# A change to a kernel

A Trainium2 kernel in raw Bass. Each change is traced through the code before it is run; then its result is given, and at the end why.

## The inputs

From the reference program:

~~~python
D_MODEL = 1024
BATCH = 1
SEQ = 128
DEPTH = 2
DEC_BATCH = 1
DEC_SEQ = 256
PAST_LEN = 128
GRID_W = 64
N_EVEN = (DEPTH + 1) // 2
N_ODD = DEPTH // 2
EPS = 1e-6
GLA_HEADS = 4
GLA_DK = D_MODEL // 16
GLA_DV = D_MODEL // 8
GLA_RANK = 16
GLA_CHUNK = 64
GLA_GATE_TAU = 16.0
GMLP_GROUPS = 4
GMLP_DIM = D_MODEL // 8
GMLP_CHUNK = 128
ATT_HEADS = 8
ATT_KV_HEADS = 2
HEAD_DIM = D_MODEL // ATT_HEADS
Q_BLOCK = 128
ROPE_THETA = 10000.0
MOE_GROUPS = 4
MOE_PER_GROUP = 8
N_EXPERTS = MOE_GROUPS * MOE_PER_GROUP
MOE_TOPK = 2
D_EXPERT = D_MODEL // 4
GLA_QK_W = GLA_HEADS * GLA_DK
GLA_V_W = GLA_HEADS * GLA_DV
GMLP_W = GMLP_GROUPS * GMLP_DIM
EVEN_SPLITS = (GLA_QK_W, 2 * GLA_QK_W, 2 * GLA_QK_W + GLA_V_W, 2 * GLA_QK_W + 2 * GLA_V_W,
               2 * GLA_QK_W + 2 * GLA_V_W + GLA_RANK, 2 * GLA_QK_W + 2 * GLA_V_W + 2 * GLA_RANK,
               2 * GLA_QK_W + 2 * GLA_V_W + 2 * GLA_RANK + GMLP_W)
EVEN_MIX = GLA_V_W + GMLP_W
ATT_Q_W = ATT_HEADS * HEAD_DIM
~~~

The reference program's inputs, by name, type and shape:

~~~text
x_prompt: float32 [1, 128, 1024]
x_sample: float32 [1, 256, 1024]
state_gla: float32 [1, 1, 2, 4, 64, 128]
cache_k: float32 [1, 1, 128, 2, 128]
cache_v: float32 [1, 1, 128, 2, 128]
c: float32 [1, 1024]
c_ctx: float32 [1024]
w_mod: float32 [2, 1024, 6144]
b_mod: float32 [2, 6144]
norm1_g: float32 [2, 1024]
norm2_g: float32 [2, 1024]
w_in_even: float32 [1, 1024, 2592]
w_gate_up: float32 [1, 2, 16, 256]
b_gate_up: float32 [1, 2, 256]
gla_norm_g: float32 [1, 128]
w_spatial: float32 [1, 4, 128, 128]
b_spatial: float32 [1, 4, 128]
w_out_even: float32 [1, 1024, 1024]
w_in_odd: float32 [1, 1024, 1536]
q_norm_g: float32 [1, 128]
k_norm_g: float32 [1, 128]
w_out_odd: float32 [1, 1024, 1024]
w_router_group: float32 [2, 1024, 4]
b_router_group: float32 [2, 4]
w_router_expert: float32 [2, 1024, 32]
b_router_expert: float32 [2, 32]
w_exp_gate: float32 [2, 32, 1024, 256]
w_exp_up: float32 [2, 32, 1024, 256]
w_exp_down: float32 [2, 32, 256, 1024]
final_norm_g: float32 [1024]
~~~

## The kernel

This version passes the check below. Parts that the changes do not touch are left out, as marked.

~~~python
from contextlib import ExitStack
import numpy as np
import concourse.bass as bass
from concourse import mybir
P = 128
D = 1024
KC = D // P
NB = 3
T = NB * P
EPS = 1e-6
COLS = 512
RING = 6
# ... lines 13 to 16 left out
GROUPS = 4
ATT_HEADS, KV_HEADS, HD = 8, 2, 128
N_EXP, PER_GROUP, MOE_GROUPS = 32, 8, 4
F_EXP = D // 4
PAIRS = N_EXP // 2
SLOTS = 32
HEAVY, LIGHT = 6, 10
PASSES = 2 * HEAVY + LIGHT
MAX_ROUNDS = T // (2 * SLOTS)
# ... lines 26 to 37 left out
def shape_constants():
# ... lines 39 to 58 left out
    return {
        "k_ident": np.eye(P, dtype=np.float32),
        "k_before": (i[:, None] < i[None, :]).astype(np.float32),
        "k_iota": np.broadcast_to(np.arange(PLACES, dtype=np.float32), (P, PLACES)).copy(),
        "k_masks": masks,
        "k_pick": pick,
        "k_rope": rope,
        "k_dest": np.concatenate([np.broadcast_to(1.0 + i[:, None, None] + (T * np.arange(2))[None, :, None] + (P * np.arange(NB))[None, None, :],
                                                  (P, 2, NB)).astype(np.float32).reshape(P, 2 * NB),
                                  np.where((i // SLOTS) % 3 == 0, 0.0, NOWHERE).astype(np.float32)[:, None]], axis=1),
    }
MOD_GROUPS = {
    "front": [(0, 1), (0, 0)],
    "even": [(0, 2)],
    "gate": [(0, 3)],
    "scale": [(0, 4)],
    "norm_1": [(0, 5)],
    "router": [(1, 0)],
    "places": [(1, 1)],
    "norm_2": [(1, 2), (1, 4)],
    "attention": [(1, 3)],
    "norm_3": [(1, 5)],
}
MODS = [m for group in MOD_GROUPS.values() for m in group]
FRONT = len(MOD_GROUPS["front"])
MOD_BANKS = {"even": (4, 4), "gate": (0, 1), "scale": (2, 3), "norm_1": (5, 3), "router": (2, 3), "places": (2, 3), "norm_2": (2, 3),
# ... lines 85 to 91 stand in the diff
    for name, chunks in MOD_GROUPS.items():
        if name == group:
            return range(start, start + len(chunks))
        start += len(chunks)
def group_of(i):
    return next(name for name in MOD_GROUPS if i in mods(name))
def weight_chunks():
    def of(group):
        return [("mod", 2 * i + half) for i in mods(group) for half in range(2)]
    first = of("front") + [("even_in", 0)]
    for step in EVEN_PLAN:
        if step == "part":
            first += of("even")
        elif step in ("v0", "g0", "vg0", "u0"):
            first.append(("even_in", {"v0": 1, "g0": 2, "vg0": 3, "u0": 4}[step]))
    first += of("gate") + of("scale") + [("even_out", n) for n in range(2)] + of("norm_1") + of("router") + of("places")
    second = of("norm_2") + [("odd_in", n) for n in range(3)] + of("attention") + [("odd_out", n) for n in range(2)] + of("norm_3")
# ... lines 109 to 127 left out
def build(nc, d, outs):
    ctx = ExitStack()
    sems = {}
    def S(name):
        if name not in sems:
            sems[name] = ctx.enter_context(nc.semaphore(name))
        return sems[name]
# ... lines 135 to 138 left out
    with ctx:
        ring = sb("ring", RING * 4096)
        x_t = sb("x", NB * D)
        h_t = sb("h", NB * D)
        ht_t = sb("ht", KC * T)
        gs_t = sb("shift_scale", 4 * D)
        gt_t = sb("gate_rows", 2 * D)
        ar = sb("arena", 11264)
        ident = sb("ident", P)
        before = sb("before", P)
# ... lines 149 to 154 left out
        cond_t = sb("cond_silu", KC * 34)
        small = sb("small", 272)
        psum = ctx.enter_context(nc.psum_tensor("psum", [P, 8, 512], F32))
        mod_rows = nc.dram_tensor("mod_rows", (2, 6, 2, D), F32, kind="Internal").ap()
        h_rows = [nc.dram_tensor(f"h_rows_{l}", (T, D), F32, kind="Internal").ap() for l in range(2)]
        X = x_t[:, :].rearrange("p (b n) -> p b n", b=NB)
        H = h_t[:, :].rearrange("p (b n) -> p b n", b=NB)
        HT = ht_t[:, :].rearrange("p (b k t) -> p b k t", b=NB, k=KC)
        GS = gs_t[:, :].rearrange("p (a s n) -> p a s n", a=2, s=2)
        GT = gt_t[:, :].rearrange("p (s n) -> p s n", s=2)
        RC = ring[:, :].rearrange("p (r k n) -> p r k n", r=RING, k=KC)
        RG = ring[:, :].rearrange("p (r e k n) -> p r e k n", r=RING, e=2, k=KC)
        RD = ring[:, :].rearrange("p (r e k n) -> p r e k n", r=RING, e=2, k=2)
        RS = ring[:, :].rearrange("p (r e n) -> p r e n", r=RING, e=2)
        def bank(b):
            return psum[:, b, :]
# ... lines 171 to 195 left out
        col_tmp, col_gain, col_shift = (vm(16, "p (k s) -> p k s", k=KC) for _ in range(3))
# ... lines 197 to 200 left out
        ATT = ve(12 * P, "p (i t) -> p i t", i=12)
        V = ve(NB * 512, "p (b n) -> p b n", b=NB)
        SG = ve(NB * 512, "p (b n) -> p b n", b=NB)
        VG = ve(NB * 512, "p (b n) -> p b n", b=NB)
        U = ve(GROUPS * T, "p (g t) -> p g t", g=GROUPS)
        u_flat = U.rearrange("p g t -> p (g t)")
        WST = ve(GROUPS * P, "p (g t) -> p g t", g=GROUPS)
        bias_raw = u_flat[0:64, 512:1024]
        cond = WST.rearrange("p g t -> p (g t)")[:, 0:KC * 2].rearrange("p (k s) -> p k s", s=2)
        WA = VG[:, 0:1, 0:256].rearrange("p o (k n) -> p (o k) n", k=KC)
# ... lines 211 to 228 left out
        BN = BB.rearrange("p c t -> p (c t)")[:, 0:12 * 8].rearrange("p (i n) -> p i n", i=12)
        UPD = [QK.rearrange("p c t -> p (c t)")[:, i * 512:(i + 1) * 512] for i in range(2)]
        vo = View(ar)
        QKV = vo(NB * 1536, "p (b n) -> p b n", b=NB)
        KT = vo(KV_HEADS * 4 * P, "p (g b t) -> p g b t", g=KV_HEADS, b=4)
        CK = vo(256)
        CV = vo(256)
        ROPE = vo(256, "p (b c n) -> p b c n", b=2, c=2)
        GQ, GK = vo(P), vo(P)
        PR0 = vo(1536)
        SQ_QK = vo(1536)
        ROPE_TMP = [SQ_QK[:, 0:512], SQ_QK[:, 512:1024], PR0[:, 0:512], PR0[:, 512:1024]]
        UPD_O = ROPE_TMP[0:2]
        QT = H[:, :, :].rearrange("p b n -> p (b n)").rearrange("p (h t) -> p h t", h=8)
        vg_ = View(gs_t)
        PR = [PR0.rearrange("p (h n) -> p h n", h=4), vg_(1536, "p (h n) -> p h n", h=4)]
# ... lines 245 to 251 stand in the diff
        WR = vx(KC * 36, "p (k n) -> p k n", k=KC)
        BR = vx(40)[0:1, 0:36]
        oh_sum = vx(4 * 32, "p (b n) -> p b n", b=4)
        def rounded_at(name, cols):
            tile = rounded(name, "arena", vx.at, cols)
            vx(cols)
            return tile
        Y_HI = rounded_at("y_top", 512)
        Y_LO = rounded_at("y_low", 512)
        in_slot = vx(6 * 2 * SLOTS, "p (i s) -> p i s", i=6)
        SGM = [vx(256, parts=2 * SLOTS) for _ in range(2)]
        HID = [vx(256, parts=2 * SLOTS) for _ in range(2)]
        to_token = [rounded_at(f"to_token_{v}", T) for v in range(2)]
        UPD_M = [vx(512) for _ in range(2)]
        key_add, key, rank, larger, light = vx(PAIRS), vx(PAIRS), vx(PAIRS), vx(PAIRS), vx(PAIRS)
        order = vx(PAIRS)
        LG = vx(NB * 36, "p (b n) -> p b n", b=NB)
        g_max, g_idx, g_sum, g_prob = vx(3), vx(3), vx(3), vx(3)
        g_tmp = vx(12, "p (b n) -> p b n", b=NB)
        e_mask = vx(NB * 32, "p (b n) -> p b n", b=NB)
        top_v = vx(NB * 8, "p (b n) -> p b n", b=NB)
        top_i = vx(NB * 8, "p (b n) -> p b n", b=NB)
        top_f = vx(NB * 2, "p (b n) -> p b n", b=NB)
        gates = vx(6, "p (j b) -> p j b", j=2)
        oh = [vx(NB * 32, "p (b n) -> p b n", b=NB) for _ in range(2)]
        rival = vx(NB * 2, "p (b n) -> p b n", b=NB)
        pos = vx(6, "p (j b) -> p j b", j=2)
        passed = vx(6 * 11, "p (i k) -> p i k", i=6)
        h32, i64 = vx(6), vx(6)
        ef, odd, slot_p, slot_c = vx(6), vx(6), vx(6), vx(6)
        rank_t, is_heavy, place_a, place_b = (vx(6) for _ in range(4))
        n_max, n_light, n_rounds, n_tmp, n_tmp2 = vx(1), vx(1), vx(1), vx(5), vx(5)
        rounds = vx(1)
        in_pair = vx(12 * PLACES, "p (i f c) -> p i f c", i=6, f=2)
# ... lines 286 to 288 left out
        in_first = vx(24, "p (i c) -> p i c", i=6)
        first_row, first_tmp = vx(4), vx(4)
        tab_tmp = vx(PLACES)
        tab = vx(3 * PLACES, "p (f c) -> p f c", f=3)
        from_row = [vx(1) for _ in range(2)]
        token = [vx(2) for _ in range(2)]
        ACC = ht_t[:, :].rearrange("p (b n) -> p b n", b=NB)
        iota32 = iota[:, 0:32]
        def col_src(j):
            name, n = CHUNKS[j]
            if name == "mod":
                l, part = MODS[n // 2]
                c = 2 * part + n % 2
                return d["w_mod"][l].rearrange("(p k) n -> p k n", k=KC)[:, :, c * COLS:(c + 1) * COLS]
            if name == "even_in":
                c = EVEN_COLS[n]
                return d["w_in_even"][0].rearrange("(k p) n -> p k n", k=KC)[:, :, c:c + COLS]
            if name == "even_out":
                return d["w_out_even"][0].rearrange("(k p) n -> p k n", k=KC)[:, :, n * COLS:(n + 1) * COLS]
            if name == "odd_in":
                return d["w_in_odd"][0].rearrange("(p k) n -> p k n", k=KC)[:, :, n * COLS:(n + 1) * COLS]
            return d["w_out_odd"][0].rearrange("(k p) n -> p k n", k=KC)[:, :, n * COLS:(n + 1) * COLS]
# ... lines 311 to 332 left out
        def _(sp):
# ... lines 334 to 338 left out
            with nc.allow_non_contiguous_dma(reason="small vectors by channel"):
                sp.dma_start(cond[:, :, 0:1].rearrange("p k s -> p (k s)"), d["c_ctx"].rearrange("(p k) -> p k", k=KC)).then_inc(S("cond_in"), 16)
                sp.dma_start(cond[:, :, 1:2].rearrange("p k s -> p (k s)"), d["c"][0].rearrange("(p k) -> p k", k=KC)).then_inc(S("cond_in"), 16)
            sp.dma_start(ident[:, :], d["k_ident"]).then_inc(S("front_small"), 16)
            sp.dma_start(pick[:, :], d["k_pick"]).then_inc(S("front_small"), 16)
            sp.dma_start(bias_rows[0:16, :], d["b_mod"][0, 0:2 * D].rearrange("(r c) -> r c", c=P)).then_inc(S("front_small"), 16)
            sp.dma_start(bias_rows[16:24, :], d["norm1_g"][0].rearrange("(r c) -> r c", c=P)).then_inc(S("front_small"), 16)
            for j in range(len(FIRST)):
                if j == 2 * FRONT + 1:
                    for r in (0, 32):
                        sp.dma_start(bias_raw[r:r + 24, :], d["b_mod"].rearrange("l (n c) -> (l n) c", c=COLS)).then_inc(S("mod_small"), 16)
                        for part in range(2):
                            gains = d[("norm1_g", "norm2_g")[part]].rearrange("l (h c) -> (l h) c", c=COLS)
                            sp.dma_start(bias_raw[r + 24 + 4 * part:r + 28 + 4 * part, :], gains).then_inc(S("mod_small"), 16)
# ... lines 353 to 355 left out
            def experts(l, before_first):
# ... lines 357 to 360 left out
                R = rounds_of(sp, l)
# ... lines 362 to 375 left out
            R = experts(0, lambda slot: used_up(sp, last_in(slot, len(FIRST))))
# ... lines 377 to 391 left out
        def _(pool):
            def load(dst, src, sem):
                pool.dma_start(dst, src).then_inc(S(sem), 16)
            def load_rows(u, part, dst, sem):
                n = dst.shape[1]
                l = u // 2
                src = mod_rows[l, 3 * (u % 2) + part[0]:3 * (u % 2) + part[1]].rearrange("a s n -> (a s n)")
                pool.dma_start(dst, src.rearrange("(o n) -> o n", o=1).broadcast_to([P, n])).then_inc(S(sem), 16)
            with nc.allow_non_contiguous_dma(reason="small vectors by channel"):
                load(WA, d["w_in_even"][0].rearrange("(k p) n -> p k n", k=KC)[:, :, A_COL:A_COL + 2 * GLA_RANK], "decay_small")
# ... lines 402 to 404 left out
            for j in range(4):
                for a in range(2):
                    rows = slice(32 * j + a * GLA_RANK, 32 * j + (a + 1) * GLA_RANK)
# ... lines 408 to 422 left out
            def load_router(l):
                with nc.allow_non_contiguous_dma(reason="router weights"):
                    load(WR[:, :, 0:4], d["w_router_group"][l].rearrange("(k p) n -> p k n", k=KC), "router_in")
                    load(WR[:, :, 4:36], d["w_router_expert"][l].rearrange("(k p) n -> p k n", k=KC), "router_in")
                    load(BR[:, 0:4], d["b_router_group"][l].rearrange("(o n) -> o n", o=1), "router_in")
                    load(BR[:, 4:36], d["b_router_expert"][l].rearrange("(o n) -> o n", o=1), "router_in")
            def store_mod(i, rows, sem):
                l, part = MODS[i]
                for half in range(2):
                    pool.dma_start(mod_rows[l, part, :, half * COLS:(half + 1) * COLS], rows[2 * half:2 * half + 2, :]).then_inc(S(sem), 16)
# ... lines 433 to 443 left out
            store_rest("even")
# ... lines 445 to 453 left out
            store_rest("gate")
            store_rest("scale")
# ... lines 456 to 461 left out
            def experts(l):
                u = 2 * l + 1
                def M(name):
                    return S(f"moe{l}_{name}")
# ... lines 466 to 470 left out
                for v in range(2):
                    pool.memset(XS[v], 0.0).then_inc(S("rows_cleared"), 1)
# ... lines 473 to 475 left out
                if l == 0:
                    store_rest("router")
# ... lines 478 to 481 left out
                def gather(q, v, static=False):
# ... lines 483 to 486 left out
                    pool.indirect_dma_start(XS[v], None, h_rows[l], bass.IndirectOffsetOnAxis(ap=from_row[v][:, 0:1].bitcast(U32), axis=0),
# ... lines 488 to 499 left out
                if l == 0:
                    store_rest("places")
# ... lines 502 to 507 left out
                R = rounds_of(pool, l)
# ... lines 509 to 515 left out
            store_rest("norm_2")
# ... lines 517 to 533 left out
            load(GS[:, 0, 0, :], d["final_norm_g"].rearrange("(o n) -> o n", o=1).broadcast_to([P, D]), "rows_in")
# ... lines 535 to 540 left out
        def _(pe):
# ... lines 542 to 545 left out
            def turn(b, first_bank, ready, count):
                pe.wait_ge(S(ready), count)
                for half in range(2):
                    for kk in range(4):
                        t = pe.transpose(psum[:, first_bank + half, kk * P:(kk + 1) * P], H[:, b, 4 * half + kk:D:KC], ident[:, :])
                    t.then_inc(S("turned"), 1)
            def turn_flat(b):
                pe.wait_ge(S("h_ready"), 2 * b + 2)
                for half in range(2):
                    for kk in range(4):
                        k = 4 * half + kk
                        t = pe.transpose(psum[:, 2 * b + half, kk * P:(kk + 1) * P], H[:, b, k * P:(k + 1) * P], ident[:, :])
                    t.then_inc(S("turned"), 1)
            def turn_for_router(u, b):
                if b > 0:
                    transposed(u, b - 1)
                for half in range(2):
                    pe.wait_ge(S("h_ready"), 2 * NB * u + 2 * b + half + 1)
                    for kk in range(4):
                        k = 4 * half + kk
                        t = pe.transpose(psum[:, ROUTER_TURN_BANK[u] + half, kk * P:(kk + 1) * P], H[:, b, k * P:(k + 1) * P], ident[:, :])
# ... lines 567 to 570 left out
            def project(to, b, w, cols=COLS):
                for k in range(KC):
                    mm = pe.matmul(psum[:, to, 0:cols], HT[:, b, k, :], w[:, k, :], start=(k == 0), stop=(k == KC - 1))
                return mm
            def project_out(first, last, w, sem):
                for c in range(first, last):
                    b, n = divmod(c, 2)
                    project(OUT_BANKS[2][c], b, w[n]).then_inc(S(sem), 1)
            def mod_products(i):
                if i < FRONT:
                    to = 6
                    if i >= 1:
                        pe.wait_ge(S("mod_part_sb"), i)
                else:
                    to, sum_bank = MOD_BANKS[group_of(i)]
                    pe.wait_ge(S("mod_part_sb"), i)
                    if (to == sum_bank or scaled(i - 1)) and i > FRONT:
                        pe.wait_ge(S("rest_row_ready"), i - FRONT)
                for half in range(2):
                    w = chunk("mod", 2 * i + half)
                    for r in range(2):
                        for j in range(4):
                            k = 4 * r + j
                            mm = pe.matmul(psum[32 * j:32 * j + 32, to, :], cond_silu[:, k, 2 - 2 * half:34 - 2 * half], w[:, k, :],
                                           start=(half == 0 and r == 0), stop=(half == 1 and r == 1))
                    mm.then_inc(S("mod_part_ps"), 1)
            def mod_sum(i):
                l, part = MODS[i]
                bias = 12 * l + 2 * part
                gain = 24 + 4 * (part // 3) + 2 * l
                pe.wait_ge(S("mod_part_sb"), i + 1)
                gain_bank, to = MOD_BANKS[group_of(i)]
# ... lines 603 to 609 left out
                pe.matmul(psum[0:4, to, :], pick[:, 0:4], parts, start=True, stop=False)
                pe.matmul(psum[0:4, to, :], pick_bias[:, 2 * bias:2 * bias + 4], mod_bias[:, :], start=False, stop=True).then_inc(S("mod_sum_ps"), 1)
            def mod_columns(i):
                pe.wait_ge(S("mod_part_sb"), i + 1)
                for kk in range(4):
                    to = psum[:, 7 - i, 0:16].rearrange("p (h k s) -> p k h s", h=2, k=4)[:, kk]
                    mm = pe.matmul(to, mod_part[i][:, kk * P:(kk + 1) * P], pick[:, 0:4], start=True, stop=True)
                mm.then_inc(S("mod_columns"), 1)
# ... lines 618 to 620 left out
            pe.transpose(psum[:, 7, 16:40], bias_rows, ident[0:24, 0:24])
# ... lines 622 to 628 left out
            for r in range(2):
                for j in range(4):
                    mm = pe.matmul(psum[32 * j:32 * j + 32, 6, 0:T], WA[:, 4 * r + j, :], HT[:, :, 4 * r + j, :], start=(r == 0), stop=(r == 1))
            mm.then_inc(S("decay_in_ps"), 1)
            def by_channel(to, w, c):
                for k in range(KC):
                    mm = pe.matmul(psum[:, to, 0:T], w[:, k, c * P:(c + 1) * P], HT[:, :, k, :], start=(k == 0), stop=(k == KC - 1))
                return mm
# ... lines 637 to 643 left out
            def scores(n):
# ... lines 645 to 651 left out
                for i in range(6):
                    for r in range(2):
                        rows = slice(64 * r, 64 * r + 64)
                        b, c = divmod(i, 2)
                        mm = pe.matmul(psum[:, 2 * r + i // 4, (i % 4) * P:(i % 4 + 1) * P], src[rows, 2 + c, b * P:(b + 1) * P],
                                       src[rows, c, b * P:(b + 1) * P], start=True, stop=True)
                mm.then_inc(S("scores_ps"), 1)
            def turn_to_end():
# ... lines 660 to 662 left out
                for a in range(2):
                    for jc in range(4):
                        t = pe.transpose(psum[:, (7, 4)[a], jc * P:(jc + 1) * P], E2[:, 2 + a, jc % 2, (jc // 2) * P:(jc // 2 + 1) * P], ident[:, :])
                    t.then_inc(S("sides_turned"), 1)
            def states():
                pe.wait_ge(S("kdt_ready"), 2)
                for a in range(2):
                    for j in range(2):
                        blk = j if a == 0 else 2 * j
                        for h in range(GLA_HEADS):
                            c, r = divmod(h, 2)
                            mm = pe.matmul(psum[64 * r:64 * r + 64, (7, 4)[a], (2 * j + c) * P:(2 * j + c + 1) * P],
                                           KDT[:, 4 * a + 2 * j + c, 64 * r:64 * r + 64], V[:, blk, h * P:(h + 1) * P], start=True, stop=True)
                mm.then_inc(S("state_ps"), 1)
# ... lines 677 to 679 left out
            even_mod = mods("even")[0]
            for step in EVEN_PLAN:
                if isinstance(step, int):
                    scores(step)
                elif step == "part":
# ... lines 685 to 688 left out
                elif step == "wst":
                    pe.wait_ge(S("q_ready"), 1)
                    pe.wait_ge(S("even_first"), 16 * 2)
                    for g in range(GROUPS):
                        t = pe.transpose(psum[:, 4, g * P:(g + 1) * P], WS_RAW[:, g, :], ident[:, :])
# ... lines 694 to 712 left out
            gate, scale = mods("gate")[0], mods("scale")[0]
            pe.wait_ge(S("att_merged"), 16)
            mod_products(gate)
            up(2, w)
            mod_sum(gate)
            mod_products(scale)
            up(3, w)
            mod_sum(scale)
            pe.wait_ge(S("states_ready"), 2)
            for b in range(NB):
                if b > 0:
                    pe.wait_ge(S("rest_row_ready"), b + 1)
                for h in range(GLA_HEADS):
                    c, r = divmod(h, 2)
                    to = psum[:, b, h * P:(h + 1) * P]
                    mm = pe.matmul(to, ATT[:, 6 * r + 2 * b + c, :], V[:, b, h * P:(h + 1) * P], start=True, stop=(b == 0))
                    if b > 0:
                        fwd = (S0 if b == 1 else S1)[:, 0, h, :]
                        bwd = (S1 if b == 1 else S0)[:, 1, h, :]
                        pe.matmul(to, E2[:, 0, c, (b - 1) * P:b * P], fwd, start=False, stop=False)
                        mm = pe.matmul(to, E2[:, 1, c, (b - 1) * P:b * P], bwd, start=False, stop=True)
                mm.then_inc(S("gla_out"), 1)
            pe.wait_ge(S("u_ready"), 4)
            pe.wait_ge(S("decay_small"), 16 * 11)
            for b in range(NB):
                to = bank((3, 7, 4)[b])
                pe.wait_ge(S("vg_normed"), b + 1)
                pe.matmul(to, ones[0:1, :], spatial_bias, start=True, stop=False)
                for g in range(GROUPS):
                    mm = pe.matmul(to[:, g * P:(g + 1) * P], VG[:, b, g * P:(g + 1) * P], WST[:, g, :], start=False, stop=(g == GROUPS - 1))
                mm.then_inc(S("spatial_ps"), 1)
            def out_part(c, first):
                b, n = divmod(c, 2)
                for k in range(4) if first else range(4, KC):
                    mm = pe.matmul(bank(OUT_BANKS[0][c]), HT[:, b, k, :], w[n][:, k, :], start=(k == 4), stop=(k == 3))
                if first:
                    mm.then_inc(S("even_out_ps"), 1)
            def turn_out(b):
                pe.wait_ge(S("o_ready"), b + 1)
                for k in range(4):
                    t = pe.transpose(psum[:, b, k * P:(k + 1) * P], H[:, b, k * P:(k + 1) * P], ident[:, :])
# ... lines 754 to 777 left out
            def experts(l):
                u = 2 * l + 1
                def M(name):
                    return S(f"moe{l}_{name}")
                pe.wait_ge(S("router_in"), 16 * 4 * (l + 1))
                def logits(b):
                    transposed(u, b)
                    to = psum[:, 7, b * 36:(b + 1) * 36]
                    for k in range(KC):
                        pe.matmul(to, HT[:, b, k, :], WR[:, k, :], start=(k == 0), stop=False)
                    return pe.matmul(to, ones[0:1, :], BR, start=False, stop=True)
# ... lines 789 to 796 left out
                if l == 0:
                    mod_products(mods("router")[0])
# ... lines 799 to 801 left out
                for a in range(NB):
                    mm = pe.matmul(psum[:, 6, (a + 1) * 32:4 * 32], ones[:, :], oh_sum[:, a:a + 1, :].broadcast_to([P, NB - a, 32]),
                                   start=False, stop=(a == NB - 1))
                mm.then_inc(S("routing_ps"), 1)
                if l == 0:
                    mod_sum(mods("router")[0])
                    mod_products(mods("places")[0])
                pe.wait_ge(S("routing_sb"), 3 * l + 2)
                for i in range(6):
                    for side in range(2):
                        rows = slice(2 * SLOTS * side, 2 * SLOTS * (side + 1))
                        mm = pe.matmul(psum[rows, 5, 0:4], in_slot[:, i, :], in_first[:, i, :], start=(i == 0), stop=(i == 5))
                mm.then_inc(S("routing_ps"), 1)
                if l == 0:
                    mod_sum(mods("places")[0])
                pe.wait_ge(S("routing_sb"), 3 * l + 3)
                for i in range(6):
                    for side in range(2):
# ... lines 820 to 838 stand in the diff
                                    mm.then_inc(M("back_ps"), 1)
                def results_of(q):
                    pe.wait_ge(M("y_top"), q + 3)
                    pe.wait_ge(M("y_low"), q + 3)
                    pe.wait_ge(M("to_token"), q + 2)
                    pe.wait_ge(M("added"), q * 6 + 12)
                def one_pass(r, p):
                    q = r * PASSES + p
                    v = p % 2
                    heavy = p < 2 * HEAVY
                    place = p // 2 if heavy else p - HEAVY
                    u = place % 2
                    new_weights = not heavy or p % 2 == 0
                    def weights_in(a):
                        slot = 3 * u + a
                        pe.wait_ge(S(f"{('first', 'second')[l]}_in_{slot}"), (r * PAIRS + (place - u)) * 8 + 16 + landed[slot])
                    if new_weights:
                        weights_in(0)
                        weights_in(1)
                    pe.wait_ge(M("x_sb"), q + 1)
                    pe.wait_ge(M("hidden"), q + 2)
                    if l == 0 and p == 0:
                        pe.wait_ge(S("rest_row_ready"), mods("places")[0] - FRONT + 1)
                    for k in range(KC):
# ... lines 863 to 869 stand in the diff
                    if p == 0:
                        pe.wait_ge(S("table_ready"), 2 * l + 2)
                        pe.wait_ge(S("rows_cleared"), 7 * l + 7)
                    results_of(q - 1)
                    combine(q - 1, 1 - v, range(0, 2))
                    pe.wait_ge(M("hidden"), q + 3)
                    pe.sem_inc(S("pe_waited"), 1)
                    for k in range(2):
                        t = pe.transpose(psum[:, 2, 256 + 2 * SLOTS * k:256 + 2 * SLOTS * (k + 1)], HID[v][:, k:256:2], ident[0:2 * SLOTS, 0:2 * SLOTS])
                    t.then_inc(M("hidden_ps"), 1)
                    combine(q - 1, 1 - v, range(2, 3))
                    pe.wait_ge(M("hidden_t"), q + 1)
                    if new_weights:
                        weights_in(2)
                    for k in range(2):
                        for n in range(2):
                            for e in range(2):
                                to = 2 * SLOTS * n + SLOTS * e
                                mm = pe.matmul(psum[to:to + SLOTS, 4, :], HTS[v][:, k, SLOTS * e:SLOTS * (e + 1)],
                                               RD[:, 3 * u + 2, e, k, n * 512:(n + 1) * 512], start=(k == 0), stop=(k == 1))
                    mm.then_inc(M("down"), 1)
                part_ = (FIRST, SECOND)[l]
                start_ = l * len(FIRST)
                landed = [16 * sum(slot_of(start_ + j) == slot for j in range(len(part_))) for slot in range(RING)]
                pe.sem_inc(M("back_ps"), 6)
                pe.sem_inc(M("hidden_ps"), 2)
                pe.sem_inc(M("down"), 2)
                pe.wait_ge(S("rest_row_ready"), mods(f"norm_{u}")[0] - FRONT + 1)
                turn_rows(0, 0)
                R = rounds_of(pe, l)
                with pe.Fori(0, R) as r:
                    for p in range(PASSES):
                        one_pass(r, p)
                last = R * PASSES - 1
                results_of(last)
                combine(last, 1, range(0, NB))
                return last
            last = experts(0)
            gate, gain = mods("norm_2")
            mod_products(gate)
            pe.wait_ge(S("moe0_added"), last * 6 + 14)
            mod_sum(gate)
            mod_products(gain)
            w = chunk("odd_in", 0)
            for b in range(NB):
                if b > 0:
                    transposed(2, b - 1)
                turn(b, 0, "h_ready", 2 * NB * 2 + 2 * b + 2)
                transposed(2, b)
                project(4 + b, b, w).then_inc(S("odd_in_ps"), 1)
                if b == 0:
                    mod_sum(gain)
            w = chunk("odd_in", 1)
            pe.wait_ge(S("rest_row_ready"), gain - FRONT + 1)
            for b in range(NB):
                project((7, 2, 3)[b], b, w).then_inc(S("odd_in_ps"), 1)
            w = chunk("odd_in", 2)
            for i in range(6):
                part, b = divmod(i, 3)
                if i < 4:
                    pe.wait_ge(S("qkv_ready"), i + 1)
                cols = slice(256 * part, 256 * part + 256)
# ... lines 932 to 939 left out
            for g in range(KV_HEADS):
                t = pe.transpose(psum[:, 7, g * P:(g + 1) * P], CK[:, g * P:(g + 1) * P], ident[:, :])
            t.then_inc(S("sides_turned"), 1)
            def turn_heads(to, b, cols, heads):
                for h in range(heads):
                    t = pe.transpose(to[:, h * P:(h + 1) * P], QKV[:, b, cols + h * P:cols + (h + 1) * P], ident[:, :])
                return t
            for half in range(2):
# ... lines 948 to 950 left out
                for b in range(NB):
                    turn_heads(bank(3 * half + b), b, 512 * half, 4).then_inc(S("heads_turned"), 1)
            pe.wait_ge(S("heads_t_ready"), 1)
            pe.wait_ge(S("qk_normed"), 3)
            for b in range(NB):
                t = turn_heads(psum[:, 6 + b // 2, (b % 2) * 256:(b % 2) * 256 + 256], b, D, KV_HEADS)
                if b >= 1:
                    t.then_inc(S("heads_turned"), 1)
            def att_scores(i):
# ... lines 960 to 964 left out
                for hh in range(4):
                    mm = pe.matmul(psum[:, hh, 0:keys.shape[1] * P], QT[:, 4 * g + hh, b * P:(b + 1) * P], keys, start=True, stop=True)
                    if hh % 2 == 1:
                        mm.then_inc(S("att_scores_ps"), 1)
            def turn_probs(i):
# ... lines 970 to 972 left out
                for kb in range(1 if i < 2 else 3):
                    for hh in range(4):
                        t = pe.transpose(psum[:, 4 + kb, hh * P:(hh + 1) * P], PR[i % 2][:, hh, kb * P:(kb + 1) * P], ident[:, :])
                t.then_inc(S("probs_turned"), 1)
            def att_values(i):
# ... lines 978 to 982 left out
                for kb in range(blocks):
# ... lines 984 to 987 left out
                    mm = pe.matmul(bank(7), vals, PT[:, kb, :], start=(kb == 0), stop=(kb == blocks - 1))
                mm.then_inc(S("probs_t_used"), 1)
# ... lines 990 to 1003 left out
        def att_out(act, i):
            b, g = divmod(i, 2)
            act.wait_ge(S("probs_t_used"), i + 1)
            act.copy(OT[:, b, 4 * g:4 * g + 4, :], bank(7).rearrange("p (h t) -> p h t", h=4)).then_inc(S("att_out_ready"), 1)
        @block.scalar
        def _(act):
            def norm_block(u, b):
                for n in range(2):
# ... lines 1012 to 1015 left out
                    cols = slice(n * 512, (n + 1) * 512)
                    a = act.activation(H[:, b, cols], X[:, b, cols], ACT.Square, scale=D ** -0.5, accum_out=ss[:, 2 * b + n:2 * b + n + 1])
# ... lines 1018 to 1023 left out
            def mod_part_copy(i):
                act.wait_ge(S("mod_part_ps"), 2 * i + 2)
                act.copy(rest_buffers(i)[0], bank(MOD_BANKS[group_of(i)][0])).then_inc(S("mod_part_sb"), 1)
            def mod_row_copy(i):
                part_bank, sum_bank = MOD_BANKS[group_of(i)]
                _, rows, gains = rest_buffers(i)
                act.wait_ge(S("mod_sum_ps"), i - FRONT + 1)
                if scaled(i):
                    act.copy(gains, psum[0:4, part_bank, :])
                    act.activation(rows, psum[0:4, sum_bank, :], ACT.Identity, bias=1.0).then_inc(S("rest_row_ready"), 1)
                else:
                    act.copy(rows, psum[0:4, sum_bank, :]).then_inc(S("rest_row_ready"), 1)
# ... lines 1036 to 1039 left out
            def ht_block(u, b, both=True):
                first_bank = 0 if u == 2 else ROUTER_TURN_BANK[u]
                for half in range(2 if both else 1):
                    act.wait_ge(S("turned"), 6 * TURNS.index(u) + 2 * b + half + 1)
                    act.copy(HT[:, b, 4 * half:4 * half + 4, :],
                             bank(first_bank + half).rearrange("p (k t) -> p k t", k=4)).then_inc(S(("ht_top", "ht_low")[half]), 1)
# ... lines 1046 to 1052 left out
            for i in range(FRONT):
                act.wait_ge(S("mod_part_ps"), 2 * i + 2)
                act.copy(mod_part[i], bank(6)).then_inc(S("mod_part_sb"), 1)
            act.wait_ge(S("columns_ready"), 1)
            for b in range(NB):
                s = min(b, 1)
                act.wait_ge(S("turned"), 2 * b + 1)
                for k in range(4):
                    a = act.activation(HT[:, b, k, :], psum[:, 2 * b, k * P:(k + 1) * P], ACT.Identity, bias=col_shift[:, k, s:s + 1], scale=col_gain[:, k, s:s + 1])
                a.then_inc(S("ht_top"), 1)
            act.wait_ge(S("decay_in_ps"), 1)
            act.copy(AT, psum[:, 6, 0:T]).then_inc(S("decay_in_ready"), 1)
            def evacuate(name, dst, b):
                act.wait_ge(S(f"{name}_ps"), b + 1)
                act.copy(dst[:, b, :], bank(5 + b)).then_inc(S(f"{name}_ready"), 1)
# ... lines 1068 to 1072 left out
            act.activation(EZ, EZ, ACT.Exp, scale=-1.0).then_inc(S("z_logs"), 1)
# ... lines 1074 to 1076 left out
            def level_exp(n):
                act.wait_ge(S("decays_ready"), n)
                act.activation(EX[(n - 1) % 2], EX[(n - 1) % 2], ACT.Exp, scale=1.0 / GLA_TAU).then_inc(S("decays_exp"), 1)
            def to_end_exps():
                act.wait_ge(S("sums_ready"), 1)
                act.activation(E2[:, 0], BF[:, :, P:T], ACT.Exp, scale=1.0 / GLA_TAU)
                act.activation(E2[:, 1], BB[:, :, P:T], ACT.Exp, scale=1.0 / GLA_TAU)
                act.activation(E2[:, 2:4], E2[:, 2:4], ACT.Exp, scale=1.0 / GLA_TAU)
                act.activation(dec_f.rearrange("p (c o) -> p c o", o=1), BF[:, :, 2 * P - 1:2 * P], ACT.Exp, scale=1.0 / GLA_TAU)
                act.activation(dec_b.rearrange("p (c o) -> p c o", o=1), BB[:, :, 2 * P:2 * P + 1], ACT.Exp, scale=1.0 / GLA_TAU).then_inc(S("to_end_exp"), 1)
# ... lines 1087 to 1089 left out
            even_mod = mods("even")[0]
            for step in EVEN_PLAN:
# ... lines 1092 to 1099 left out
                elif step == "part":
# ... lines 1101 to 1103 left out
                elif step == "kdt":
                    inverse_root("ln", ln_v, ln_rs)
                    for a in range(2):
                        act.wait_ge(S("sides_turned"), a + 2)
                        act.copy(KDT[:, 4 * a:4 * a + 4, :].rearrange("p i t -> p (i t)"), bank((7, 4)[a])).then_inc(S("kdt_ready"), 1)
# ... lines 1109 to 1119 left out
            gate, scale = mods("gate")[0], mods("scale")[0]
            mod_part_copy(gate)
            up(2)
            mod_row_copy(gate)
            mod_part_copy(scale)
            up(3)
            mod_row_copy(scale)
# ... lines 1127 to 1133 left out
            for b in range(NB):
                act.wait_ge(S("o_turned"), b + 1)
                act.copy(HT[:, b, 0:4, :], bank(b).rearrange("p (k t) -> p k t", k=4)).then_inc(S("o_ht"), 1)
            def experts(l):
                u = 2 * l + 1
                def M(name):
                    return S(f"moe{l}_{name}")
                def store_rows(b):
                    act.wait_ge(S("h_ready"), 2 * NB * u + 2 * b + 2)
                    act.dma_start(h_rows[l][b * P:(b + 1) * P, :], H[:, b, :]).then_inc(S("h_stored"), 16)
                norm_block(u, 0)
                norm_block(u, 1)
                ht_block(u, 0)
                store_rows(0)
                norm_block(u, 2)
                ht_block(u, 1)
                store_rows(1)
                mod_part_copy(mods(f"norm_{u}")[0])
                ht_block(u, 2, both=False)
                store_rows(2)
                mod_row_copy(mods(f"norm_{u}")[0])
                act.wait_ge(S("router_sub"), l + 1)
                act.activation(g_tmp, g_tmp, ACT.Exp)
                act.activation(rival[:, :, 0:1], rival[:, :, 1:2], ACT.Exp).then_inc(S("router_exp"), 1)
                if l == 0:
                    mod_copies(mods("router"))
# ... lines 1160 to 1166 stand in the diff
                    last_of_pair = p >= 2 * HEAVY or p % 2 == 1
                    act.wait_ge(M("gate_up"), q + 1)
                    if last_of_pair:
                        act.sem_inc(M("gate_up_used"), 1)
                    act.wait_ge(M("hidden"), q + 1)
                    act.activation(SGM[v], psum[2 * SLOTS:4 * SLOTS, 2, 0:256], ACT.Silu).then_inc(M("gated"), 1)
                    x_copy(q + 1)
                    act.wait_ge(M("token_looked_up"), q * 2 + 2)
                    act.wait_ge(M("back_ps"), q * 6 + 12)
                    act.wait_ge(M("down"), q + 3)
                    if last_of_pair:
                        act.sem_inc(M("down_used"), 1)
                    act.activation(Y_HI, bank(4), ACT.Copy, scale=token[v][:, 1:2]).then_inc(M("y_top"), 1)
                act.sem_inc(M("y_top"), 2)
                x_copy(0)
                R = rounds_of(act, l)
# ... lines 1183 to 1186 left out
            gate, gain = mods("norm_2")
            mod_part_copy(gate)
            norm_block(2, 0)
            mod_row_copy(gate)
# ... lines 1191 to 1197 left out
            for i in range(12):
                act.wait_ge(S("odd_in_ps"), i + 1)
                if i < 6:
                    n, b = divmod(i, 3)
                    act.copy(QKV[:, b, n * 512:(n + 1) * 512], bank((4, 5, 6, 7, 2, 3)[i])).then_inc(S("qkv_ready"), 1)
# ... lines 1203 to 1205 left out
                part, b = divmod(i - 6, 3)
                act.copy(QKV[:, b, D + 256 * part:D + 256 * part + 256], psum[:, (4 + i - 6) % 8, 0:256]).then_inc(S("qkv_ready"), 1)
# ... lines 1208 to 1213 left out
            act.copy(KT[:, :, 1, :], psum[:, 7, 0:256].rearrange("p (g t) -> p g t", g=2)).then_inc(S("heads_t_ready"), 1)
            for i in range(6):
                half, b = divmod(i, 3)
                act.wait_ge(S("heads_turned"), i + 1)
                act.copy(QT[:, 4 * half:4 * half + 4, b * P:(b + 1) * P],
                         bank(i).rearrange("p (h t) -> p h t", h=4)).then_inc(S("heads_t_ready"), 1)
            act.wait_ge(S("heads_turned"), 7)
            act.copy(KT[:, :, 0:3:2, :], bank(6).rearrange("p (b g t) -> p g b t", b=2, g=2)).then_inc(S("heads_t_ready"), 1)
            act.wait_ge(S("heads_turned"), 8)
            act.copy(KT[:, :, 3, :], psum[:, 7, 0:256].rearrange("p (g t) -> p g t", g=2)).then_inc(S("heads_t_ready"), 1)
            for i in range(6):
# ... lines 1225 to 1227 left out
                for hh in range(4):
                    if hh % 2 == 0:
                        act.wait_ge(S("max_ready"), 2 * i + hh // 2 + 1)
                    a = act.activation(PR[i % 2][:, hh, 0:n], psum[:, hh, 0:n], ACT.Exp, bias=att_max[:, i, hh:hh + 1],
                                       scale=HD ** -0.5, accum_out=att_sum[:, i, hh:hh + 1])
# ... lines 1233 to 1241 left out
        def _(dve):
# ... lines 1243 to 1261 left out
            def norm_apply(u, b):
# ... lines 1263 to 1271 left out
                for n in range(2):
                    cols = slice(n * 512, (n + 1) * 512)
                    link(dve.scalar_tensor_tensor(H[:, b, cols], X[:, b, cols], root, GS[:, 1, s, cols], ALU.mult, ALU.mult))
                    dve.tensor_tensor(H[:, b, cols], H[:, b, cols], GS[:, 0, s, cols], ALU.add).then_inc(S("h_ready"), 1)
            def ht_low(u, b, at):
                dve.wait_ge(S("turned"), 6 * TURNS.index(u) + 2 * b + 2)
                dve.tensor_copy(HT[:, b, 4:8, :], bank(at).rearrange("p (k t) -> p k t", k=4)).then_inc(S("ht_low"), 1)
            def update(u, ps, buf):
                dve.wait_ge(S("gate_in"), 16 * (u + 1))
                for c in range(6):
                    b, n = divmod(c, 2)
                    cols = slice(n * 512, (n + 1) * 512)
                    dve.wait_ge(S(ps), c + 1)
                    link(dve.tensor_tensor(buf[n], bank(OUT_BANKS[u][c]), GT[:, min(b, 1), cols], ALU.mult))
# ... lines 1286 to 1294 left out
            def over_streams(cols):
                return cols.rearrange("p (k s) -> p k s", s=1).broadcast_to([P, KC, 2])
            def found_columns(at):
                return psum[:, at, 0:16].rearrange("p (k s) -> p k s", k=KC)
# ... lines 1299 to 1323 left out
            for c in range(2):
                for b in range(NB):
                    blk = slice(b * P, (b + 1) * P)
# ... lines 1327 to 1351 left out
            def merge(n):
# ... lines 1353 to 1355 left out
                for r in range(2):
                    att = ATT[:, 6 * r:6 * r + 6, :]
                    if n == 0:
                        eye = ident[:, :].rearrange("p (o t) -> p o t", o=1).broadcast_to([P, 6, P])
# ... lines 1360 to 1374 left out
            for n in range(1, 8):
# ... lines 1376 to 1380 left out
                if n == 1:
                    dve.wait_ge(S("sides_turned"), 1)
                    dve.tensor_copy(WST.rearrange("p g t -> p (g t)"), bank(4)).then_inc(S("spatial_ready"), 1)
# ... lines 1384 to 1406 left out
            for a_ in range(2):
                for h in range(GLA_HEADS):
                    c, r = divmod(h, 2)
                    rows = slice(64 * r, 64 * r + 64)
# ... lines 1411 to 1422 left out
            for b in range(NB):
                heads = slice(4 * b, 4 * b + 4)
# ... lines 1425 to 1428 left out
                for h in range(GLA_HEADS):
                    cols = slice(h * P, (h + 1) * P)
# ... lines 1431 to 1433 left out
                dve.tensor_tensor(HT[:, b, 4:8, :], bank((3, 7, 4)[b]).rearrange("p (g t) -> p g t", g=GROUPS), U[:, :, b * P:(b + 1) * P],
                                  ALU.mult).then_inc(S("ob_ready"), 1)
            update(0, "even_out_ps", UPD)
            def experts(l):
                u = 2 * l + 1
                def M(name):
                    return S(f"moe{l}_{name}")
# ... lines 1441 to 1445 left out
                dve.sem_inc(M("added"), 6)
# ... lines 1447 to 1492 left out
                dve.scalar_tensor_tensor(slot_p, odd, float(SLOTS), p6, ALU.mult, ALU.add)
                link(dve.scalar_tensor_tensor(passed, p6.rearrange("p (i k) -> p i k", k=1).broadcast_to(shape), 1.0 / SLOTS, after_half, ALU.mult, ALU.is_ge))
                link(dve.tensor_reduce(h32, passed, AX.X, ALU.add))
                dve.scalar_tensor_tensor(slot_c, ef, 2.0, h32, ALU.mult, ALU.add)
                link(dve.scalar_tensor_tensor(slot_p, h32, -float(SLOTS), slot_p, ALU.mult, ALU.add))
# ... lines 1498 to 1501 left out
                dve.tensor_tensor(in_slot, across(2 * SLOTS), along(slot_p, 2 * SLOTS), ALU.is_equal)
# ... lines 1503 to 1551 left out
                dve.scalar_tensor_tensor(n_tmp, n_max.broadcast_to([P, MAX_ROUNDS - 1]), 0.5 / SLOTS, more, ALU.mult, ALU.is_gt)
                link(dve.scalar_tensor_tensor(n_tmp2, n_light.broadcast_to([P, MAX_ROUNDS - 1]), 1.0 / SLOTS, more, ALU.mult, ALU.is_gt))
# ... lines 1554 to 1568 left out
                def add_half(q, c):
                    b, n = divmod(c, 2)
                    dve.wait_ge(M("back_ps"), q * 6 + (13 + c))
                    acc = ACC[:, b, n * 512:(n + 1) * 512]
                    dve.tensor_tensor(acc, acc, bank(BACK_BANKS[c]), ALU.add).then_inc(M("added"), 1)
# ... lines 1574 to 1576 left out
                    return v.rearrange("p (f o) -> p f o", o=1)
                def lookup(q, v):
                    dve.wait_ge(M("back_ps"), q * 6 + 6)
                    dve.wait_ge(M("y_top"), q + 1)
                    dve.wait_ge(M("y_low"), q + 1)
                    dve.tensor_copy(one(token[v][:, 0:1]), column(0, q)).then_inc(M("token_looked_up"), 1)
                    dve.tensor_copy(one(token[v][:, 1:2]), column(2, q)).then_inc(M("token_looked_up"), 1)
                    dve.wait_ge(M("token_looked_up"), q * 2 + 2)
                    for b in range(NB):
                        a = dve.tensor_scalar(to_token[v][:, b * P:(b + 1) * P], iota[:, 0:P], float(b * P), token[v][:, 0:1],
                                              ALU.add, ALU.is_equal)
                    a.then_inc(M("to_token"), 1)
                def one_pass(r, p):
                    q = r * PASSES + p
                    v = p % 2
                    lookup(q, v)
                    dve.wait_ge(M("gated"), q + 1)
# ... lines 1594 to 1604 stand in the diff
                dve.wait_ge(S("table_ready"), 2 * l + 2)
                dve.wait_ge(S("rows_cleared"), 7 * (l + 1))
                R = rounds_of(dve, l)
                with dve.Fori(0, R) as r:
                    for p in range(PASSES):
                        one_pass(r, p)
                last = R * PASSES - 1
                dve.wait_ge(M("added"), last * 6 + 12)
                dve.wait_ge(S("gate_in"), 16 * (u + 1))
                def update_block(b):
                    dve.wait_ge(M("added"), last * 6 + (14 + 2 * b))
                    for n in range(2):
                        cols = slice(n * 512, (n + 1) * 512)
                        link(dve.tensor_tensor(UPD_M[n], ACC[:, b, cols], GT[:, min(b, 1), cols], ALU.mult))
                        dve.tensor_tensor(X[:, b, cols], X[:, b, cols], UPD_M[n], ALU.add).then_inc(S("x_updated"), 1)
                add_half(last, 0)
                add_half(last, 1)
                update_block(0)
                add_half(last, 2)
                add_half(last, 3)
                norm_block(u + 1, 0)
                add_half(last, 4)
                add_half(last, 5)
# ... lines 1628 to 1698 left out
~~~

## The check

Each version is built for the chip and then run in the instruction-level simulator with its race detector on. The run must end, and the outputs must be finite and agree with the reference within bounds. A version can fail by a data race, a semaphore race, a deadlock, NaN or inf, wrong values, a read of memory that it has not written, or a refusal by the build. The simulator fills memory that was never written with NaN and refuses most reads of bytes that still belong to an earlier tile.

## Change 1, to the kernel above

~~~diff
--- before.py
+++ after.py
@@ -85,7 +85,8 @@
              "attention": (2, 3), "norm_3": (0, 1)}
 OUT_BANKS = {0: (5, 6, 3, 7, 4, 0), 2: (6, 7, 0, 1, 2, 3)}
 ROUTER_TURN_BANK = {1: 1, 3: 4}
-BACK_BANKS = (6, 3, 1, 7, 5, 6)
+BACK_BANKS = (6, 3, 1, 7, 6, 3)
+X_BANKS = (0, 5)
 EVEN_PLAN = ["v0", 0, "v1", "wst", 1, "v2", 2, "g0", 3, "g1", 4, "g2", 5, "part", "vg0", 6, "sum", "vg1", 7, "vg2", "u0", "kdt", "u1", "states"]
 def mods(group):
     start = 0
@@ -245,7 +246,7 @@
         PT = vg_(1536, "p (k n) -> p k n", k=3)
         OT = HT
         vx = View(ar)
-        XT = vx(KC * 2 * SLOTS, "p (k s) -> p k s", k=KC)
+        XT = vx(KC * 2 * SLOTS, "p (e k s) -> p e k s", e=2, k=KC)
         HTS = [vx(4 * SLOTS, "p (k s) -> p k s", k=2) for _ in range(2)]
         vx(256)
         XS = [vx(D) for _ in range(2)]
@@ -820,19 +821,19 @@
                         rows = slice(2 * SLOTS * side, 2 * SLOTS * (side + 1))
                         mm = pe.matmul(psum[rows, 7, 0:2 * PLACES], in_slot[:, i, :], in_pair[:, i], start=(i == 0), stop=(i == 5))
                 mm.then_inc(S("routing_ps"), 1)
-                both_sides = ident[:, :].rearrange("p (a s) -> p a s", a=4)[:, 0:4:3, :]
                 def turn_rows(q, v):
                     pe.wait_ge(M(f"gathered_{v}"), (q - v) * 8 + 16)
                     pe.sem_inc(S("pe_waited"), 1)
                     for k in range(KC):
-                        t = pe.matmul(psum[:, 0, 2 * SLOTS * k:2 * SLOTS * (k + 1)], XS[v][:, k:D:KC], both_sides, start=True, stop=True)
+                        for n, side in zip(X_BANKS, (slice(0, SLOTS), slice(3 * SLOTS, 4 * SLOTS))):
+                            t = pe.transpose(psum[:, n, SLOTS * k:SLOTS * (k + 1)], XS[v][side, k:D:KC], ident[side, side])
                     t.then_inc(M("x_ps"), 1)
                 def combine(q, v, blocks):
                     for b in blocks:
                         for part, rows in enumerate((Y_HI, Y_LO)):
                             for n in range(2):
-                                if b == NB - 1 and part == 0 and n == 1:
-                                    pe.wait_ge(M("added"), q * 6 + 13)
+                                if b == NB - 1 and part == 0:
+                                    pe.wait_ge(M("added"), q * 6 + (13 + n))
                                 side = slice(2 * SLOTS * n, 2 * SLOTS * (n + 1))
                                 mm = pe.matmul(bank(BACK_BANKS[2 * b + n]), to_token[v][side, b * P:(b + 1) * P], rows[side, :], start=(part == 0), stop=(part == 1))
                                 if part == 1:
@@ -863,7 +864,7 @@
                         for a in range(2):
                             for e in range(2):
                                 to = 2 * SLOTS * (1 - a) + SLOTS * e
-                                mm = pe.matmul(psum[to:to + SLOTS, 2, 0:256], XT[:, k, SLOTS * e:SLOTS * (e + 1)], RG[:, 3 * u + a, e, k, :],
+                                mm = pe.matmul(psum[to:to + SLOTS, 2, 0:256], XT[:, e, k, :], RG[:, 3 * u + a, e, k, :],
                                                start=(k == 0), stop=(k == KC - 1))
                     mm.then_inc(M("gate_up"), 1)
                     turn_rows(q + 1, 1 - v)
@@ -1160,7 +1161,7 @@
                     mod_copies(mods("places"))
                 def x_copy(q):
                     act.wait_ge(M("x_ps"), q + 1)
-                    act.copy(XT.rearrange("p k s -> p (k s)"), bank(0)).then_inc(M("x_sb"), 1)
+                    act.copy(XT.rearrange("p e k s -> p e (k s)"), psum[:, X_BANKS[0]::X_BANKS[1], 0:KC * SLOTS]).then_inc(M("x_sb"), 1)
                 def one_pass(r, p):
                     q = r * PASSES + p
                     v = p % 2
@@ -1594,11 +1595,12 @@
                     dve.wait_ge(M("hidden_ps"), q + 1)
                     dve.tensor_tensor(HID[v], SGM[v], psum[0:2 * SLOTS, 2, 0:256], ALU.mult).then_inc(M("hidden"), 1)
                     dve.wait_ge(M("added"), q * 6 + 6)
-                    add_half(q - 1, 0)
+                    for c in range(2):
+                        add_half(q - 1, c)
                     dve.wait_ge(M("hidden_ps"), q + 3)
                     dve.wait_ge(M("down"), q + 1)
                     dve.tensor_copy(HTS[v].rearrange("p k s -> p (k s)"), psum[:, 2, 256:256 + 4 * SLOTS]).then_inc(M("hidden_t"), 1)
-                    for c in range(1, 6):
+                    for c in range(2, 6):
                         add_half(q - 1, c)
                     dve.wait_ge(M("y_top"), q + 3)
                     dve.scalar_tensor_tensor(Y_LO, bank(4), token[v][:, 1:2], Y_HI, ALU.mult, ALU.subtract).then_inc(M("y_low"), 1)
~~~

### Trace

1. Hunks in order.
 - `BACK_BANKS` goes from (6,3,1,7,5,6) to (6,3,1,7,6,3). `X_BANKS = (0, 5)` is new.
 - `XT` keeps its 512 columns but is viewed as (e k s).
 - `turn_rows` drops the matmuls against `both_sides` into bank 0. Two 32-row transposes per k now go to banks 0 and 5.
 - `combine` waits on `added` for both halves of block 2.
 - The gate/up matmul reads `XT[:, e, k, :]`.
 - `x_copy` reads banks 0 and 5 with a bank step of 5.
 - DVE runs `add_half` 0 and 1 before the `HTS` copy, and 2 to 5 after it.

2. Are the transposes legal? `XS[v][side, k:D:KC]` is [32, 128], `ident[side, side]` is [32, 32] on the same partitions (0–31 or 96–127), and the output is [128, 32]. The Trainium skill's TensorE page allows row tiles at starts 0, 32, 64 and 96. The k_dest expression `(i // SLOTS) % 3 == 0` picks rows 0–31 and 96–127, which are the rows the old `both_sides` picked. Columns 32k to 32k+31 reach 256 at k=7, inside a bank. The shapes hold.

3. Two row tiles must not write one bank at once, as the PSUM page says. Rows 0–31 always go to bank 0 and rows 96–127 to bank 5. In `combine`, n=0 uses rows 0–63 and banks 6, 1, 6; n=1 uses rows 64–127 and banks 3, 7, 3. Each bank keeps one row tile here.

4. Does `x_copy` see complete data? `t.then_inc(M("x_ps"), 1)` sits on the last transpose, k=7 into bank 5. Matmuls complete in program order according to the TensorE page, so bank 0 is complete too. `psum[:, 0::5, 0:256]` selects banks 0 and 5, shape [128, 2, 256], matching `XT` as "p e (k s)". `XT[:, e, k, :]` then holds expert e, chunk k. The next `turn_rows(q + 1, ...)` follows `pe.wait_ge(M("x_sb"), q + 1)`, so the copy has finished before the banks are rewritten.

5. Who held bank 5 before `turn_rows(0, 0)`?
 - For l=0, norm_1 has banks (5, 3). PE waits on `rest_row_ready` for `norm_1` first, which follows ACT's read of `part_bank`.
 - The `in_first` product is in bank 5. Its result feeds the first gather through `first_row` and `from_row`. PE waits on `gathered_0` at 16, and on `routing_sb` at 3l+3 earlier. The DVE read itself is left out, so the exact line is not visible.
 - For l=1, the router turns use banks 4 and 5. `logits(b)` begins with `transposed(u, b)`, so by its name the evacuation is awaited; its body is left out.
 
 Nothing printed shows a conflict here.

6. `added` counts. DVE starts with 6, and pass q runs `add_half(q - 1, c)`, so `add_half(q, c)` brings the count to 6q+13+c. In `combine(q)`, the wait at 6q+13+n for n=0 covers c=0, which frees bank 6. For n=1 it is 6q+14, covering c=1 and freeing bank 3. First trip, q=-1: the waits are 7 and 8. `back_ps` starts at 6, and blocks 0 and 1 lift it to 10; `add_half(-1, 0)` and `(-1, 1)` need 7 and 8. In a middle trip, q=5, the waits are 43 and 44, met by c=0 and c=1. The reuse inside a pass is guarded.

7. Could the new wait deadlock? PE issues blocks 0 and 1, then waits for `hidden`, then issues the hidden transposes, then block 2. DVE increments `hidden` before the two adds, and the adds need only block 0. DVE's `hidden_ps` wait needs transposes that precede block 2. After the loop, `combine(last, 1, range(0, NB))` waits for c=0 and c=1, which DVE runs straight away. There is no cycle.

8. Across passes, `results_of(q)` waits `added` at 6q+12. That means all six halves of q-1 have been added, so c=4 in bank 6 and c=5 in bank 3 are read before blocks 0 of q overwrite them.

9. Who takes banks 3 and 6 after the loop? After `last = experts(0)`, PE runs:
 `mod_products(gate)`
 `pe.wait_ge(S("moe0_added"), last * 6 + 14)`
 `mod_sum(gate)`
 The printed table gives `"norm_2": (2, 3)`, so `mod_sum` has `gain_bank, to = (2, 3)` and writes `psum[0:4, 3, :]` with `start=True`. The count last*6+14 means c=1 is done, by step 6. In the old layout that was the only half in bank 3, since c=5 lay in bank 6. In the new layout c=5 also lies in bank 3 and is added only at last*6+18.

10. Does something else order that write after `add_half(last, 5)`? DVE runs adds 0 and 1, `update_block(0)`, adds 2 and 3, `norm_block(u + 1, 0)`, then 4 and 5. PE's other printed wait in `mod_sum` is `mod_part_sb` at i+1. It comes from ACT's `mod_part_copy(gate)`, which precedes ACT's `norm_block(2, 0)` and depends on `mod_part_ps` alone. `mod_products(gate)` writes bank 2 and waits only for earlier mod copies and its weights. Lines 603 to 609 of `mod_sum` are left out, but the function is shared by many groups, and the explicit `moe0_added` wait is placed outside it. So, on the printed lines, PE may write rows 0–3 of bank 3 once c=1 is added, while DVE still has to read c=5 from that bank.

11. How would it show? The matmul write and the DVE read of bank 3, partitions 0–3, have no order between them. PE is four adds, an update and a norm ahead of DVE, so the overwrite would typically land first. The Trainium skill's PSUM page also names any two engines on one bank and quadrant as a collision. Wrong values in block 2's second half would follow, but the race detector meets the unordered pair first.

12. Remaining places: after l=0 `turn(b, 0, ...)` takes banks 0 and 1, and `project(4 + b, ...)` takes 4, 5 and 6, both after `h_ready` waits. `XT` did not grow, so space is unchanged.

13. Weighing: the transposes, counts and bank reuse inside the loop are consistent. The fault is the fixed threshold last*6+14 before `mod_sum(gate)`, which no longer covers all readers of bank 3. The forecast is a data race on bank 3 between that matmul and `add_half(last, 5)`.

Verdict before the run: it fails with a data race (chance of passing: 6 in 100).

### Result

The version failed with a data race.

~~~text
PsumBankConflict: PSUM bank conflict (core 0): DVE READ(psum) and the earlier PE WRITE(psum) both use PSUM bank 3, partitions 0-31, and nothing orders them: the earlier instruction is PE instruction #2214 and engine DVE is only synchronized with PE instructions through #2213.
Prior Instruction I-3766 :  PE Matmult wait:S[rest_row_ready]>=6 out=[dt.float32@psum_set+1536:[[4096, 4], [1, 512]]] in=[dt.float32@ring_set+4096:[[24576, 128], [1, 512]], dt.float32@pick_set:[[68, 128], [1, 4]]] start_tensor_calc=True stop_tensor_calc=False tile_size=(128, 32) tile_position=(0, 0) 
Current Instruction I-9985 : DVE TensorTensor wait:S[moe0_back_ps]>=R[DVE_tmp_9982] out=[dt.float32@ht_set+2560:[[3072, 128], [1, 512]]] in=[dt.float32@ht_set+2560:[[3072, 128], [1, 512]], dt.float32@psum_set+1536:[[4096, 128], [1, 512]]] op=AluOpType.add  update:S[moe0_added]++1
~~~

## Trying a fix

Steps 9 and 10 found this fault. The PE write to `psum_set+1536` is `mod_sum(gate)` in bank 3; the DVE read into `ht_set+2560` is `add_half(last, 5)`, since 2 * 1024 + 512 = 2560. The repair moves the norm_2 sums to bank 7, whose reader c=3 ends at count 16.

~~~diff
--- before.py
+++ after.py
@@ -82,5 +82,5 @@
 MODS = [m for group in MOD_GROUPS.values() for m in group]
 FRONT = len(MOD_GROUPS["front"])
-MOD_BANKS = {"even": (4, 4), "gate": (0, 1), "scale": (2, 3), "norm_1": (5, 3), "router": (2, 3), "places": (2, 3), "norm_2": (2, 3),
+MOD_BANKS = {"even": (4, 4), "gate": (0, 1), "scale": (2, 3), "norm_1": (5, 3), "router": (2, 3), "places": (2, 3), "norm_2": (2, 7),
              "attention": (2, 3), "norm_3": (0, 1)}
 OUT_BANKS = {0: (5, 6, 3, 7, 4, 0), 2: (6, 7, 0, 1, 2, 3)}
@@ -909,5 +909,5 @@
             gate, gain = mods("norm_2")
             mod_products(gate)
-            pe.wait_ge(S("moe0_added"), last * 6 + 14)
+            pe.wait_ge(S("moe0_added"), last * 6 + 16)
             mod_sum(gate)
             mod_products(gain)
~~~

Add c raises the count to last*6+13+c, so 16 covers c=3, the last reader of bank 7. DVE runs it before `norm_block(u + 1, 0)`, so the longer wait needs nothing from PE's later work. `project((7, 2, 3)[b], ...)` follows the wait for the gain row, and bank 3 is rewritten only after the `h_ready` waits of all blocks. The risk is a left-out use of bank 7, or a fault in layer 1 not yet reached. Chance of passing: 84 in 100.

The patched version passed the check.

The run confirms that the bank conflict is gone and that the check reaches the end with no second fault; the patched version was not run on a chip. The patch cures the fault: the sums leave bank 3, and 16 = 13 + 3 covers c=3 in bank 7. It gives up the overlap of `mod_sum(gate)` with `update_block(0)` and adds 2 and 3, an order that bank 7 needs. No other printed place needs mending.

## Why change 1 failed

The count belongs to a half, not to a bank. `add_half(q, c)` raises `added` to 6q+13+c, so where only this count orders a new write to a bank, it must reach the value of the last c whose product the bank held before that write. Inside `combine`, for block 2, that is c=0 or c=1; after the loop it is the highest c in `BACK_BANKS` that uses the bank. Another wait that follows that read, such as one on `h_ready`, can order the write as well. In the kernel before the change c=1 was the only half in bank 3, and 14 sufficed. The rule comes from the code's counts; the PSUM page adds the collision rule. The fault is real on a chip: the `start=True` matmul can overwrite rows 0–3 before DVE reads them, or collide with the read.

The trace in hindsight. The forecast was right, and steps 9 and 10 decided it. The message names exactly the pair of step 10, and the wait carried by the matmul, `rest_row_ready` at 6, does not order it; this settles the doubt about the left-out lines of `mod_sum`. Step 5 rested on left-out lines for the earlier readers of bank 5; the patched version keeps `X_BANKS = (0, 5)`, and its pass shows no conflict there. That the overwrite typically lands first, as step 11 expects, was not run on a chip.

To carry over. When a change gives an accumulator's PSUM bank a second use, look up every later writer of that bank outside the loop and recompute whether its counted wait covers the last reader, not just the first.
